# A change to a kernel

A Trainium2 kernel in Tile. Each change is traced through the code before it is run; then its result is given, and at the end why.

## The inputs

From the reference program:

~~~python
D_MODEL = 2048
BATCH = 1
SEQ = 256
DEPTH = 1
CHUNK = 64
PLE_DIM = 256
EPS = 1e-6
ATT_HEAD_DIM = 64
ATT_WIDTH = D_MODEL // 2
ATT_HEADS = ATT_WIDTH // ATT_HEAD_DIM
BAND_CHUNKS = 9
MAX_REL_DIST = 256
GLA_HEADS = 4
GLA_WIDTH = D_MODEL // 2
GLA_DV = GLA_WIDTH // GLA_HEADS
GLA_KEY_WIDTH = GLA_WIDTH // 2
GLA_DK = GLA_KEY_WIDTH // GLA_HEADS
GLA_GATE_RANK = 16
GLA_GATE_TAU = 16.0
MIX_WIDTH = ATT_WIDTH + GLA_WIDTH
IN_SPLITS = (ATT_WIDTH, ATT_WIDTH, ATT_WIDTH,
             GLA_KEY_WIDTH, GLA_KEY_WIDTH,
             GLA_WIDTH, GLA_WIDTH,
             GLA_GATE_RANK)
IN_PROJ_WIDTH = sum(IN_SPLITS)
D_FF = 5632
CONV_WIDTH = 3
HEAD_DIM = 128
ATTN_HEADS = 8
RET_HEADS = 8
ATTN_WIDTH = ATTN_HEADS * HEAD_DIM
RET_WIDTH = RET_HEADS * HEAD_DIM
MIX_WIDTH_2 = ATTN_WIDTH + RET_WIDTH
IN_COLS = 3 * ATTN_WIDTH + 4 * RET_WIDTH
D_FF_2 = -(-(8 * D_MODEL) // (3 * 256)) * 256
MOBA_BLOCK = 256
MOBA_TOPK = 3
MOBA_Q_CHUNK = 32
RET_CHUNK = 128
RMS_EPS = 1e-6
def setup_inputs(seed=0):
    out = dict(first_inputs(seed))
    for name, value in second_inputs(seed + 1).items():
        if name != "x":
            out[name + "_2"] = value
    return out
def setup_inputs(seed=0):
    import zlib
    import numpy as np
    out = dict(_drawn_inputs(seed))
    spreads = {}
    factors = {'b_ffn_conv': 3.295,
     'norm_ple_w': 5.771,
     'q_norm_2': 8.0,
     'k_norm_2': 8.0,
     'g_ret_2': 2.937,
     'g_ple_2': 22.1,
     'b_ple_gate_2': 200.0}
    for name, (base, spread) in spreads.items():
        noise = np.random.default_rng([zlib.crc32(name.encode()), seed]).standard_normal(out[name].shape)
        drawn = base * np.exp(spread * noise) if base else spread * noise
        out[name] = __import__('jax').numpy.asarray(drawn.astype(out[name].dtype))
    for name, factor in factors.items():
        out[name] = (out[name] * factor).astype(out[name].dtype)
    return out
~~~

## The kernel

This version passes the check below. Parts that the changes do not touch are left out, as marked.

~~~python
import numpy as np
import concourse.bass as bass
from concourse import mybir
F32 = mybir.dt.float32
F32R = mybir.dt.float32r
I32 = mybir.dt.int32
AF = mybir.ActivationFunctionType
ALU = mybir.AluOpType
PSUM = bass.MemoryType.PSUM
P = 128
T = 256
D = 2048
KT = D // P
FF = 5632
EPS = 1e-6
FMIN = float(np.finfo(np.float32).min)
NEG = -1e30
MIX_ORDER = (0, 1, 2, 3, 8, 9, 10, 11, 4, 5, 6, 7, 12, 13, 14, 15)
HALVES = ((0, 24), (24, 44))
def weight_plan():
    tiles = []
    full = tuple(range(KT))
    def gemm(n, kts, chunks):
        for ch in chunks:
            for i in range(0, len(kts), n):
                tiles.append((kts[i : i + n], ch))
    def even(name, lo, hi, step):
        return [[(name, c, c + step)] for c in range(lo, hi, step)]
    def wide(name, lo, hi):
        gemm(2, full, even(name, lo, hi, 512))
    def narrow(name, lo, hi, kts=full):
        gemm(4, kts, even(name, lo, hi, 256))
    def ffn(gate, up, off, down):
        for a, b in HALVES:
            gemm(4, full, [[(gate, c * P, c * P + P), (up, off + c * P, off + c * P + P)] for c in range(a, b)])
            narrow(down, 0, D, tuple(range(a, b)))
    def ple(gate, proj):
        for c in range(0, D, 512):
            narrow(gate, c, c + 512)
            gemm(2, (0, 1), even(proj, c, c + 512, 512))
# ... lines 41 to 55 left out
def plan_offsets(tiles):
    out, off = [], 0
    for kts, ch in tiles:
        f = len(kts) * sum(b - a for _, a, b in ch)
        out.append((off, f))
        off += P * f
    return out, off
VEC = [
# ... lines 64 to 68 left out
VOFF = {}
# ... lines 70 to 73 left out
NV = _o
class Net:
    LOADS = 7
    HI = 4
    LO = 3
    def __init__(self, nc, tc, pools, ins, out):
        self.nc, self.tc = nc, tc
        self.sp, self.wp, self.ps = pools
        self.ins, self.out = ins, out
        self.plan = weight_plan()
        self.offs, _ = plan_offsets(self.plan)
        self.i = 0
        self.raw, self.H, self.L = {}, {}, {}
        self.ev, self.side = [], []
        self.done = set()
        self.nacc = 0
        self.forced = []
    def t(self, tag, shape, dt=F32, bufs=1, name=None):
        return self.sp.tile(shape, dt, tag=tag, name=name or tag, bufs=bufs)
    def psum(self, tag, bufs):
        return self.ps.tile([P, 512], F32, tag=tag, name=tag, bufs=bufs)
    def acc(self):
        return self.ps.tile([P, 2, 512], F32, tag="acc", name="acc", bufs=2)
    def sc(self):
        return self.psum("sc", 2)
    def tr(self):
        return self.psum("tr", 1)
    def pv(self):
        return self.psum("pv", 1)
    def cut(self, i, part):
        f = self.offs[i][1]
        return slice(0, f) if part is None else slice(part * f // 2, (part + 1) * f // 2)
    def load(self, i, part=None):
        if i >= len(self.plan):
            return
        off, f = self.offs[i]
        if part in (None, 0):
            self.raw[i] = self.wp.tile([P, 1024], F32, tag="raw", name="raw", bufs=4)
        src = self.ins["weights"][off : off + P * f].rearrange("(p f) -> p f", p=P)
        a = self.cut(i, part)
        self.nc.sync.dma_start(self.raw[i][:, a], src[:, a])
    def split_hi(self, i, part=None):
        if i >= len(self.plan):
            return
        if part in (None, 0):
            self.H[i] = self.wp.tile([P, 1024], F32R, tag="wh", name="wh", bufs=5)
        a = self.cut(i, part)
        self.nc.scalar.activation(self.H[i][:, a], self.raw[i][:, a], AF.Copy)
    def split_lo(self, i, part=None):
        if i >= len(self.plan):
            return
        if part in (None, 0):
            self.L[i] = self.wp.tile([P, 1024], F32R, tag="wl", name="wl", bufs=4)
        a = self.cut(i, part)
        r = self.raw[i]
        if part in (None, 1):
            del self.raw[i]
        self.nc.vector.tensor_sub(self.L[i][:, a], r[:, a], self.H[i][:, a].bitcast(F32))
    def slot(self, nk):
        i = self.i
        self.i += 1
        self.split_hi(i + self.HI)
        self.split_lo(i + self.LO)
        self.load(i + self.LOADS)
        self.tick()
        assert len(self.plan[i][0]) == nk
        return self.H.pop(i), self.L.pop(i), self.offs[i][1] // nk
    def step(self, q, g):
        try:
            next(g)
        except StopIteration:
            q.remove(g)
    def tick(self):
        for g in self.ev[:2]:
            self.step(self.ev, g)
        if self.side:
            self.step(self.side, self.side[0])
    def need(self, key):
        n = 0
        while key not in self.done:
            n += 1
            assert n < 10000 and (self.ev or self.side), key
            self.tick()
        if n:
            self.forced.append((self.i, key, n))
    def freeing(self, c, g):
        for v in g:
            if v:
                self.done.add(("acc", c))
            else:
                yield
        self.done.add(("acc", c))
    def wait(self, key):
        while key not in self.done:
            yield
    def begin_chunk(self):
        c = self.nacc
        self.nacc += 1
        if c >= 2:
            self.need(("acc", c - 2))
        return c, self.acc()
    def mm(self, out, lhsT, rhs, start, stop, **kw):
        self.nc.tensor.matmul(out, lhsT, rhs, start=start, stop=stop, skip_group_check=True, **kw)
    def need_acts(self, acts):
        for a in acts:
            if a[1] is not None:
                self.need(a[1])
    def prod_p(self, acts, outs, apart):
        H, L, w = self.slot(2)
        for b, o in enumerate(outs):
            for k, (x, _) in enumerate(acts):
                sl = slice(k * w + b * P, k * w + b * P + P)
                self.mm(o, H[:, sl], x[:, :T], k == 0 and (apart or b % 2 == 0), False)
                self.mm(o, H[:, sl], x[:, T:], False, False)
                self.mm(o, L[:, sl], x[:, :T], False, k == 1)
    def prod_b(self, acts, acc):
        nk = len(acts)
        for g in range(0, nk, 4):
            self.need_acts(acts[g : g + 4])
            H, L, w = self.slot(4)
            assert w == 256
            for j in range(4):
                x, _ = acts[g + j]
                for b in range(2):
                    sl = slice(j * w + b * P, j * w + b * P + P)
                    self.mm(acc[:, b, :], H[:, sl], x, g + j == 0, False)
                    self.mm(acc[:, b, T:], L[:, sl], x[:, :T], False, g + j == nk - 1)
    def prod_a(self, acts, acc):
        nk = len(acts)
        for g in range(0, nk, 2):
            self.need_acts(acts[g : g + 2])
            H, L, w = self.slot(2)
            for j in range(2):
                x, _ = acts[g + j]
                for t in range(2):
# ... lines 209 to 214 left out
                    self.mm(o, x[:, ls], H[:, sl], False, g + j == nk - 1)
    def join(self, acc, dst):
        m = self.v2(self.t("tq", [P, 512], bufs=2))
        self.nc.scalar.activation(m, acc[:, :, T:], AF.Copy)
        yield
        self.nc.vector.tensor_add(dst, m, acc[:, :, :T])
    def chunk(self, kind, acts, evict):
        c, acc = self.begin_chunk()
        (self.prod_a if kind == "A" else self.prod_b)(acts, acc)
        self.ev.append(self.freeing(c, evict(acc)))
    def v2(self, ap):
        return ap.rearrange("p (b t) -> p b t", b=2)
    def bc2(self, ap):
        return ap.unsqueeze(1).broadcast_to([P, 2, ap.shape[-1]])
    def col(self, name, j):
        o = VOFF[name] + j
        return self.vec[:, o : o + 1]
    def rsqrt(self, y, m, n):
        nc = self.nc
        sh = self.t("nsh", [P, 16], I32, bufs=2)[:, :n]
        tt = self.t("nt", [P, 16], F32, bufs=2)[:, :n]
        nc.vector.tensor_single_scalar(sh, m.bitcast(I32), 1, ALU.logical_shift_right)
        nc.vector.tensor_scalar(y.bitcast(I32), sh, -1.0, float(0x5F3759DF), ALU.mult, ALU.add)
        nc.vector.tensor_scalar(m, m, -0.5, None, ALU.mult)
        for _ in range(3):
            nc.vector.tensor_mul(tt, y, y)
            nc.vector.tensor_mul(tt, tt, m)
            nc.vector.scalar_tensor_tensor(y, tt, 1.5, y, ALU.add, ALU.mult)
    def hi(self, R, j, src, scale):
        self.nc.scalar.activation(R[:, j, 0, :], src, AF.Copy, scale=scale)
    def lo(self, R, j, src, scale):
        self.nc.vector.scalar_tensor_tensor(R[:, j, 1, :], src, scale, R[:, j, 0, :].bitcast(F32), ALU.mult, ALU.subtract)
    def square(self, src, sq, first):
        if first:
            self.nc.scalar.activation(sq, src, AF.Square)
            return None
        s = self.v2(self.t("tq", [P, 512], bufs=2))
        self.nc.scalar.activation(s, src, AF.Square)
        return s
    def square_add(self, sq, s):
        if s is not None:
            self.nc.vector.tensor_add(sq, sq, s)
    def new_sq(self, tag="sq"):
        return self.v2(self.t(tag, [P, 512], bufs=1))
    def region(self, n, name):
        return self.t(f"R{n}", [P, 8, 2, T], F32R, name=name)
    def acts_of(self, regions, n, key):
        return [(regions[k // 8][:, k % 8].rearrange("p a t -> p (a t)"), (key, k)) for k in range(n)]
    def fold(self, sq):
        self.nc.vector.tensor_add(sq[:, 0, :], sq[:, 0, :], sq[:, 1, :])
    def col_sums(self, sq, ss=None, o=0):
        ss = self.pv() if ss is None else ss
        for t in range(2):
            self.mm(ss[:, o + t * P : o + t * P + P], sq[:, 0, t * P : t * P + P], self.ones, o == 0 and t == 0, True)
        return ss[:, o : o + 2 * P : P]
    def spread(self, colv, dst, b=None, o=0):
        b = self.pv() if b is None else b
        for t in range(2):
            self.mm(b[:, o + t * P : o + t * P + P], colv[:, t : t + 1].broadcast_to([P, P]), self.ident, o == 0 and t == 0, True)
        self.nc.scalar.activation(dst, b[:, o : o + T], AF.Copy)
    def row_scale(self, sq, key):
        nc = self.nc
        rc = self.t("rc", [P, 2], bufs=2)
        rb = self.t("rb", [P, T], bufs=2)
        def run():
            self.fold(sq)
            yield
            yield
            ss = self.col_sums(sq)
            m = self.t("nm", [P, 16], bufs=2)[:, :2]
            nc.vector.tensor_scalar(m, ss, 1.0 / D, EPS, ALU.mult, ALU.add)
            self.rsqrt(rc, m, 2)
            yield
            yield
            self.spread(rc, rb)
            self.done.add(key)
            yield
        return rc, rb, run()
    def consts(self):
        nc, ins = self.nc, self.ins
        self.vec = self.t("vec", [P, NV])
        self.ident = self.t("ident", [P, P])
        self.ones = self.t("ones", [P, P])
        nc.gpsimd.memset(self.ones, 1.0)
        nc.scalar.activation(self.ident[:, 0:1], self.ones[:, 0:1], AF.Copy)
        nc.scalar.dma_start(self.vec[:, 0:16], ins["vec"][:, 0:16])
        self.X = self.t("X", [P, KT, T])
    def late_consts(self):
        nc, ins = self.nc, self.ins
        nc.sync.dma_start(self.vec[:, 16:], ins["vec"][:, 16:])
        nc.sync.dma_start(self.ident, ins["ident"])
        self.gmask = self.t("gmask", [P, P], I32)
        nc.sync.dma_start(self.gmask, ins["gmask"])
    def build(self):
        nc = self.nc
        self.consts()
        R = [self.region(0, "h0a"), self.region(1, "h0b")]
        sq = self.new_sq()
        def x_in(k, n):
            nc.sync.dma_start(self.X[:, k : k + n, :], self.ins["xT"][:, k : k + n, :])
        def first(ks):
            for f in (self.hi, self.lo):
                for k in ks:
                    f(R[k // 8], k % 8, self.X[:, k, :], self.col("norm_mix_w", k))
            for k in ks:
                self.done.add(("h", k))
# ... lines 321 to 341 left out
        def rest():
            for q in range(4, 8):
                first([2 * q, 2 * q + 1])
                yield
            s = []
            for q in range(8):
                s.append(self.square(self.X[:, 2 * q : 2 * q + 2, :], sq, q == 0))
                if q % 2:
                    yield
                    while s:
                        self.square_add(sq, s.pop(0))
            yield
            yield from rs
            self.done.add("h_end")
        self.rc, self.rb, rs = self.row_scale(sq, "rs1")
        self.ev.append(rest())
        self.mix1(self.acts_of(R, KT, "h"))
        self.ffn(1)
        self.ple(1)
        self.mix2()
        self.ffn(2)
        self.ple(2)
        assert self.i == len(self.plan)
        while self.ev or self.side:
            self.tick()
    def mix1(self, acts):
        nc = self.nc
        rc, rb = self.rc, self.rb
        R3 = self.t("R3", [P, 2, 8, T], name="qk1")
        qT, kT = R3[:, 0], R3[:, 1]
        vg = self.t("S8b", [P, 2, 1024], name="vg")
        R4 = self.t("R4", [P, 4, 4, T], name="gla")
        gq, gk, ga, gz = (R4[:, i] for i in range(4))
        glr = self.t("glr", [P, 2, 16])
        def scaled_b(dst, scale):
            def ev(acc):
                w = self.t("tU", [P, 2, T + 2], bufs=2, name="w")[:, :, :T]
                yield from self.join(acc, w)
                yield 1
                nc.vector.scalar_tensor_tensor(dst, w, scale, self.bc2(rb), ALU.mult, ALU.mult)
                yield
            return ev
        def scaled_a(dst, c0, w, key=None, extra=None):
            def ev(acc):
                yield from self.wait("rs1")
                for t in range(2):
                    nc.scalar.activation(dst[:, t, c0 : c0 + w], acc[:, t, :w], AF.Copy, scale=rc[:, t : t + 1])
                    if extra is not None:
                        nc.vector.tensor_scalar(extra[:, t, :], acc[:, t, w : w + 16], rc[:, t : t + 1], None, ALU.mult)
                    yield
                if key:
                    self.done.add(key)
            return ev
        def evk(acc):
            yield from scaled_b(gk[:, 2:4], 1.0)(acc)
            self.done.add("gk")
        self.chunk("A", acts, scaled_a(vg, 0, 512))
        self.chunk("A", acts, scaled_a(vg, 512, 256))
        self.chunk("A", acts, scaled_a(vg, 768, 256, "vg", glr))
        st = {}
        self.side.append(self.gla(gq, gk, ga, gz, glr, vg, st))
        for c in range(2):
            self.chunk("B", acts, scaled_b(gq[:, 2 * c : 2 * c + 2], 128 ** -0.5))
        self.chunk("B", acts, scaled_b(gk[:, 0:2], 1.0))
        self.chunk("B", acts, evk)
        for c in range(4):
            self.chunk("B", acts, scaled_b(qT[:, 2 * c : 2 * c + 2], 0.125))
        for c in range(4):
            self.chunk("B", acts, scaled_b(kT[:, 2 * c : 2 * c + 2], 1.0))
        self.need(("go", 3))
        va = self.t("S8b", [P, 2, 1024], name="va")
        Y0 = self.region(2, "y1a")
        Y1 = self.region(4, "y1b")
        self.chunk("A", acts, scaled_a(va, 0, 512))
        self.chunk("A", acts, scaled_a(va, 512, 512, "va"))
        side = self.att1(qT, kT, va, Y0)
        self.side.append(side)
        def evr(c):
            def ev(acc):
                rg = self.t("g4", [P, 2, 512], name="rg")
                for t in range(2):
                    nc.scalar.activation(rg[:, t, :], acc[:, t, :], AF.Silu, scale=rc[:, t : t + 1])
                yield 1
                yield
                o, rs = st["o"], st["rs"]
                for h in range(2):
                    for t in range(2):
                        hh = 2 * c + h
                        seg = o[:, t, hh * 256 : hh * 256 + 256]
                        nc.vector.scalar_tensor_tensor(
                            seg, seg, rs[:, hh * 2 + t : hh * 2 + t + 1], rg[:, t, h * 256 : h * 256 + 256], ALU.mult, ALU.mult)
                yield
                pts = {}
                for h in range(3):
                    if h:
                        hh = 2 * c + h - 1
                        for b in range(2):
                            self.lo(Y1, 2 * hh + b, pts[h - 1][:, b * T : b * T + T], self.col("gla_norm_w", b))
                            self.done.add(("y", 8 + 2 * hh + b))
                        yield
                    if h < 2:
                        hh = 2 * c + h
                        pt = pts[h] = self.sc()
                        for b in range(2):
                            for t in range(2):
                                nc.tensor.transpose(pt[:, b * T + t * P : b * T + t * P + P],
                                                    o[:, t, hh * 256 + b * P : hh * 256 + b * P + P], self.ident)
                        for b in range(2):
                            self.hi(Y1, 2 * hh + b, pt[:, b * T : b * T + T], self.col("gla_norm_w", b))
                        yield
            return ev
        self.chunk("A", acts, evr(0))
        self.chunk("A", acts, evr(1))
        acts_y = self.acts_of([Y0, Y1], KT, "y")
        self.out_proj([acts_y[k] for k in MIX_ORDER], (0, 1), "norm_ffn_w", "f1")
    def out_proj(self, acts, regs, wname, key):
        R = [self.region(r, f"{key}{r}") for r in regs]
        sq = self.new_sq()
        self.hR, self.hkey = R, key
        self.rc, self.rb, rs = self.row_scale(sq, (key, "rs"))
        for c in range(8):
            n, acc = self.begin_chunk()
            self.prod_b(acts, acc)
            self.ev.append(self.ev_resid(n, acc, c, R, sq, wname, key, rs))
    def ev_resid(self, n, acc, c, R, sq, wname, key, rs):
        ks = (2 * c, 2 * c + 1)
        x = self.x_add(n, acc, c)
        for k in ks:
            self.hi(R[k // 8], k % 8, self.X[:, k, :], self.col(wname, k))
        s = self.square(x, sq, c == 0)
        yield
        for k in ks:
            self.lo(R[k // 8], k % 8, self.X[:, k, :], self.col(wname, k))
            self.done.add((key, k))
        self.square_add(sq, s)
        yield
        if c == 7:
            yield from rs
    def x_add(self, n, acc, c):
        x = self.X[:, 2 * c : 2 * c + 2, :]
        self.nc.vector.tensor_add(x, x, acc[:, :, :T])
        self.nc.vector.tensor_add(x, x, acc[:, :, T:])
        self.done.add(("acc", n))
        return x
    def att1(self, qT, kT, va, Y0):
        nc = self.nc
        bias, Pm, PT, st = {}, {}, {}, {}
        late = []
        def fetch(g):
            if g < 8:
                b = self.t("aB", [P, 2, T], bufs=2)
                nc.sync.dma_start(b, self.ins["bias"][:, 2 * g : 2 * g + 2, :])
                nc.gpsimd.memset(b[0:64, :, 192:256], FMIN)
                bias[g] = b
        def scores(h):
            if h % 2 == 0:
                fetch(h // 2 + 1)
            b = bias[h // 2][:, h % 2, :]
            hp, blk = slice((h % 2) * 64, (h % 2) * 64 + 64), h // 2
            s = self.sc()
            self.mm(s[:, 0:128], qT[hp, blk, 0:128], kT[hp, blk, 0:128], True, True)
            self.mm(s[:, 128:384], qT[hp, blk, 128:256], kT[hp, blk, :], True, True)
            late.append(self.softmax(h, s, [b[:, 128:256], b], FMIN, Pm))
        fetch(0)
        yield from self.wait("va")
        for s in range(21):
            while late:
                late.pop(0)()
            if 2 <= s < 18:
                self.turn(s - 2, Pm, PT)
            if s < 16:
                scores(s)
            if 4 <= s < 20:
                h = s - 4
                if h % 2 == 0:
                    st["pv"] = self.pv()
                self.values(h, PT, va, st["pv"][(h % 2) * 64 : (h % 2) * 64 + 64], slice(h * 64, h * 64 + 64))
                if h % 2 == 1:
                    late.append(self.hilo_plain(Y0, h // 2, st["pv"][:, :T], "y"))
            yield
    def softmax(self, h, s, masks, floor, Pm, scale=(None, None)):
        nc = self.nc
        p = self.t("aP", [P, 384], bufs=2)
        st = self.t("ast", [P, 8], bufs=3)
        segs = ((0, 128), (128, 384))
        for i, (a, b) in enumerate(segs):
            nc.vector.tensor_tensor_reduce(p[:, a:b], s[:, a:b], masks[i], 1.0, floor, ALU.add, ALU.max, st[:, i : i + 1])
        if scale[0] is None:
            nc.vector.tensor_scalar(st[:, 2:4], st[:, 0:2], -1.0, None, ALU.mult)
        else:
            for i in range(2):
                nc.vector.tensor_scalar(st[:, 2 + i : 3 + i], st[:, i : i + 1], scale[i], -1.0, ALU.mult, ALU.mult)
        for i, (a, b) in enumerate(segs):
            nc.scalar.activation(p[:, a:b], p[:, a:b], AF.Exp, bias=st[:, 2 + i : 3 + i],
                                 scale=1.0 if scale[i] is None else scale[i], accum_out=st[:, 4 + i : 5 + i])
        Pm[h] = p
        def rest():
            nc.vector.reciprocal(st[:, 6:8], st[:, 4:6])
            for i, (a, b) in enumerate(segs):
                nc.vector.tensor_scalar(p[:, a:b], p[:, a:b], st[:, 6 + i : 7 + i], None, ALU.mult)
        return rest
    def turn(self, h, Pm, PT):
        nc = self.nc
        p = Pm.pop(h)
        t = self.tr()
        for i in range(3):
            nc.tensor.transpose(t[:, i * P : i * P + P], p[:, i * P : i * P + P], self.ident)
        o = self.t("aT", [P, 384], bufs=2)
        nc.scalar.activation(o, t[:, :384], AF.Copy)
        PT[h] = o
    def values(self, h, PT, v, out, cols):
        p = PT.pop(h)
        self.mm(out[:, 0:T], v[:, 0, cols], p[:, 0:256], True, False)
        self.mm(out[:, P:T], v[:, 1, cols], p[:, 256:384], False, True)
    def hilo_plain(self, R, j, src, key):
        nc = self.nc
        raw = self.t("dk", [P, 384], bufs=2, name="aV")[:, :T]
        nc.scalar.activation(raw, src, AF.Copy)
        nc.scalar.activation(R[:, j, 0, :], raw, AF.Copy)
        def rest():
            nc.vector.tensor_sub(R[:, j, 1, :], raw, R[:, j, 0, :].bitcast(F32))
            self.done.add((key, j))
        return rest
    def gla(self, gq, gk, ga, gz, glr, vg, st):
# ... lines 566 to 569 left out
        nc.sync.dma_start(up16, self.ins["up16"])
        yield from self.wait("vg")
        reset = self.t("g4", [P, 1024], name="greset")
        nc.gpsimd.memset(reset, 1.0)
        nc.gpsimd.memset(reset.rearrange("p (c t) -> p c t", t=64)[:, :, 0:1], 0.0)
        pt = self.tr()
# ... lines 576 to 582 left out
        for g in range(2):
            z = self.sc()
            for b in range(2):
                j = 2 * g + b
                self.mm(z[:, b * T : b * T + T], up16[:, j * P : j * P + P], glT, b == 0, True)
            for b in range(2):
                j = 2 * g + b
                nc.vector.tensor_scalar(gz[:, j, :], z[:, b * T : b * T + T], self.col("b_gla_gate", j), None, ALU.add)
        yield
        nc.scalar.activation(af, zf, AF.Abs)
        nc.scalar.activation(af, af, AF.Exp, scale=-1.0)
        yield
        nc.scalar.activation(af, af, AF.Ln, bias=1.0)
        nc.vector.scalar_tensor_tensor(zf, zf, 0.0, af, ALU.min, ALU.subtract)
        yield
        nc.vector.tensor_tensor_scan(af, reset, zf, 0.0, ALU.mult, ALU.add)
# ... lines 599 to 601 left out
        ch = lambda a: a.rearrange("p (c t) -> p c t", t=64)
        nc.scalar.activation(ge, af, AF.Exp, scale=1.0 / 16)
        yield from self.wait("gk")
        nc.vector.tensor_mul(qf, qf, ge)
        nc.vector.tensor_copy(dec.unsqueeze(2), ch(ge)[:, :, 63:64])
        yield
        nc.vector.tensor_sub(ch(zf), ch(af)[:, :, 63:64].broadcast_to([P, 16, 64]), ch(af))
        nc.scalar.activation(ge, af, AF.Exp, scale=-1.0 / 16)
        nc.scalar.activation(zf, zf, AF.Exp, scale=1.0 / 16)
        yield
        nc.vector.tensor_mul(ge, ge, kf)
        yield
        nc.vector.tensor_mul(zf, zf, kf)
        yield
        kinv = ge.rearrange("p (a t) -> p a t", a=4)
        o = self.t("S8a", [P, 2, 1024], name="go")
        ss = self.t("gss", [P, 8])
        rs = self.t("grs", [P, 8])
        st["o"], st["rs"] = o, rs
        ams, kes, Ss = {}, {}, {}
        nc.gpsimd.memset(af, 0.0)
        def first(h):
            am = ams[h] = self.v2(ga[:, h, :])
            kt = self.tr()
            at = self.sc()
            for t in range(2):
                ts = slice(t * P, t * P + P)
                nc.tensor.transpose(kt[:, ts], gz[:, h, ts], self.ident)
                self.mm(at[:, ts], kinv[:, h, ts], gq[:, h, ts], True, True)
            ke = kes[h] = self.t("ty", [P, 512], bufs=3, name="gke")[:, :T]
            nc.scalar.activation(ke, kt[:, :T], AF.Copy)
            nc.vector.copy_predicated(am, self.bc2(self.gmask), self.v2(at[:, :T]))
        def second(h):
# ... lines 635 to 637 left out
            S = Ss[h] = self.t("gS", [P, 3, T])
# ... lines 639 to 677 left out
    def ffn(self, blk):
        nc = self.nc
        hk = self.hkey
        acts = self.acts_of(self.hR, KT, hk)
# ... lines 682 to 684 left out
        key = f"p{blk}"
        for half, (a, b) in enumerate(HALVES):
            G = [self.region(r, f"g{blk}{half}{r}") for r in regs]
# ... lines 688 to 692 left out
            if half:
# ... lines 694 to 696 left out
                R = [self.region(r, f"hp{r}") for r in hn]
# ... lines 698 to 707 left out
    def ev_add(self, n, acc, c):
        self.x_add(n, acc, c)
        yield
    def put_g(self, G, gk, j, src):
        nc = self.nc
        hi, lo = G[j // 8][:, j % 8, 0, :], G[j // 8][:, j % 8, 1, :]
        nc.scalar.activation(hi, src, AF.Copy)
        yield
        nc.vector.tensor_sub(lo, src, hi.bitcast(F32))
        self.done.add((gk, j))
        yield
    def ev_glu1(self, c, cl, G, gk, rb, rskey):
        nc = self.nc
        def ev(acc):
            u = self.t("tU", [P, 2, T + 2], bufs=2)
            nc.gpsimd.memset(u[:, :, 0:2], 0.0)
            v = u[:, :, 2 : T + 2]
            yield from self.join(acc, v)
            yield 1
            yield from self.wait(rskey)
            nc.vector.tensor_mul(v, v, self.bc2(rb))
            y = self.v2(self.t("ty", [P, 512], bufs=3))
            for b in range(2):
                j = b * 44 + c
                nc.scalar.activation(y[:, b, :], u[:, b, 0:T], AF.Identity, scale=self.col("cw0", j), bias=self.col("b_ffn_conv", j))
            yield
            for b in range(2):
                j = b * 44 + c
                nc.vector.scalar_tensor_tensor(y[:, b, :], u[:, b, 1 : T + 1], self.col("cw1", j), y[:, b, :], ALU.mult, ALU.add)
                nc.vector.scalar_tensor_tensor(y[:, b, :], u[:, b, 2 : T + 2], self.col("cw2", j), y[:, b, :], ALU.mult, ALU.add)
            nc.scalar.activation(y[:, 0, :], y[:, 0, :], AF.Gelu_apprx_tanh)
            yield
            nc.vector.tensor_mul(y[:, 1, :], y[:, 0, :], y[:, 1, :])
            yield from self.put_g(G, gk, cl, y[:, 1, :])
        return ev
    def ev_glu2(self, c, cl, G, gk, rb, rskey):
        nc = self.nc
        def ev(acc):
            w = self.v2(self.t("ty", [P, 512], bufs=3))
            yield from self.join(acc, w)
            yield 1
            yield from self.wait(rskey)
            nc.vector.tensor_mul(w, w, self.bc2(rb))
            nc.scalar.activation(w[:, 0, :], w[:, 0, :], AF.Silu)
            yield
            nc.vector.tensor_mul(w[:, 1, :], w[:, 0, :], w[:, 1, :])
            yield from self.put_g(G, gk, cl, w[:, 1, :])
# ... lines 755 to 771 left out
        acts = self.acts_of(self.hR, KT, hk)
# ... lines 773 to 795 left out
    def ev_gate(self, blk, c, sig, rb, rskey):
        nc = self.nc
        def ev(acc):
            s = self.v2(self.t("ty", [P, 512], bufs=3))
            yield from self.join(acc, s)
            yield 1
            yield from self.wait(rskey)
            nc.vector.tensor_mul(s, s, self.bc2(rb))
            if blk == 1:
                nc.scalar.activation(s, s, AF.Sigmoid)
            else:
                for b in range(2):
                    nc.scalar.activation(s[:, b, :], s[:, b, :], AF.Sigmoid, bias=self.col("b_ple_gate_2", 2 * c + b))
            sig.append(s)
            yield
# ... lines 811 to 865 left out
    def mix2(self):
        nc, ins = self.nc, self.ins
        ex = self.ex
        acts = self.acts_of(ex["R"], KT, "m2")
        rf = self.t("rc", [P, 2], bufs=2, name="rf")
        rfb = self.t("rb", [P, T], bufs=2, name="rfb")
        sc = {}
# ... lines 873 to 878 left out
        def prep():
            yield from self.wait(("ple", 1, 3))
            rc = sc["c"] = self.t("rc", [P, 2], bufs=2, name="rc2")
            rb = self.t("rb", [P, T], bufs=2, name="rb2")
            self.fold(ex["sq"])
# ... lines 884 to 892 left out
            nc.vector.tensor_scalar(m[:, 0:2], ss, 1.0 / D, EPS, ALU.mult, ALU.add)
            nc.vector.reciprocal(r2, m[:, 0:2])
            nc.vector.scalar_tensor_tensor(m[:, 2:4], ssw, 1.0 / D, r2, ALU.mult, ALU.mult)
            nc.vector.tensor_scalar(m[:, 2:4], m[:, 2:4], EPS, None, ALU.add)
            self.rsqrt(y, m, 4)
            nc.vector.tensor_copy(rf, y[:, 0:2])
            nc.vector.tensor_mul(rc, y[:, 0:2], y[:, 2:4])
            nc.vector.tensor_mul(r2, rc, rc)
            nc.vector.tensor_scalar(r2, r2, 1.0 / P, None, ALU.mult)
            self.done.add("rs2")
            yield
            yield
            b = self.pv()
            self.spread(rf, rfb, b)
            self.spread(rc, rb, b, T)
            yield
            for i in range(2):
                nc.vector.tensor_mul(tr_[:, i, :], tr_[:, i, :], rb)
            self.done.add("tabR")
            yield
            for j in range(8):
                x = self.X[:, 2 * j : 2 * j + 2, :]
                nc.vector.tensor_mul(x, x, self.bc2(rfb))
                yield
            self.done.add("x2")
        self.side.append(prep())
        R1 = self.t("R1", [P, 2, 8, T], name="aqk")
        R4 = self.t("R4", [P, 2, 8, T], name="rqk")
        rsq = self.t("rsq", [P, 2, 8])
        def ev_norm(c, which):
            def ev(acc):
                yield from self.wait("rs2")
                zs, sqs = [], []
                ss = self.t("rss", [P, 2, 4])
                zs, w = [], None
                for t in range(2):
                    a4 = acc[:, t, :].rearrange("p (h d) -> p h d", h=4)
                    sq = self.t("tq", [P, 512], bufs=2)
                    sqs.append(sq)
                    nc.scalar.activation(sq, acc[:, t, :], AF.Square)
                    if t:
                        nc.vector.tensor_add(zs[0], zs[0], w)
                    z = self.t("ty", [P, 512], bufs=3).rearrange("p (h d) -> p h d", h=4)
                    w = self.t("ty", [P, 512], bufs=3).rearrange("p (h d) -> p h d", h=4)
                    zs.append(z)
                    cs = tabs[:, 2 * which, t, :].unsqueeze(1).broadcast_to([P, 4, P])
                    nc.vector.tensor_mul(z, a4, cs)
                    for h in range(2):
                        a, b = slice(h * 64, h * 64 + 64), slice(64 - h * 64, 128 - h * 64)
                        sn = tabs[:, 2 * which + 1, t, a].unsqueeze(1).broadcast_to([P, 4, 64])
                        nc.vector.tensor_mul(w[:, :, a], a4[:, :, b], sn)
                    yield
                yield 1
                nc.vector.tensor_add(zs[1], zs[1], w)
                for t in range(2):
                    nc.vector.tensor_reduce(ss[:, t, :], sqs[t].rearrange("p (h d) -> p h d", h=4), mybir.AxisListType.X, ALU.add)
                for t in range(2):
                    nc.vector.tensor_scalar(ss[:, t, :], ss[:, t, :], r2[:, t : t + 1], EPS, ALU.mult, ALU.add)
                yield
                rs = self.t("rsk", [P, 2, 4])
                flat = lambda a: a.rearrange("p a b -> p (a b)")
                self.rsqrt(flat(rs), flat(ss), 8)
                for t in range(2):
                    dst = rsq[:, t, 4 * c : 4 * c + 4] if which == 0 else rs[:, t, :]
                    nc.vector.tensor_scalar(dst, rs[:, t, :], sc["c"][:, t : t + 1], 128 ** -0.5 if which == 0 else 1.0, ALU.mult, ALU.mult)
                yield
                for t in range(2):
                    if which:
                        nc.vector.tensor_mul(zs[t], zs[t], rs[:, t, :].unsqueeze(2).broadcast_to([P, 4, P]))
                yield
                yield
                for t in range(2):
                    pt = self.sc()
                    for h in range(4):
                        nc.tensor.transpose(pt[:, h * P : h * P + P], zs[t][:, h, :], self.ident)
                    nc.scalar.activation(R1[:, which, 4 * c : 4 * c + 4, t * P : t * P + P],
                                         pt.rearrange("p (h d) -> p h d", h=4), AF.Copy)
                    yield
            return ev
        def ev_a(dst, c0, key=None):
            def ev(acc):
                yield from self.wait("rs2")
                for t in range(2):
                    nc.scalar.activation(dst[:, t, c0 : c0 + 512], acc[:, t, :], AF.Copy, scale=sc["c"][:, t : t + 1])
                    yield
                if key:
                    self.done.add(key)
            return ev
        def ev_rope(c, which):
            def ev(acc):
                v = self.t("tU", [P, 2, T + 2], bufs=2, name="w")[:, :, :T]
                yield from self.join(acc, v)
                yield 1
                yield from self.wait("tabR")
                z = R4[:, which, 2 * c : 2 * c + 2, :]
                w = self.v2(self.t("ty", [P, 512], bufs=3))
                nc.vector.tensor_mul(z, v, self.bc2(tr_[:, 0, :]))
                yield
                for h in range(2):
                    a, b = slice(h * 64, h * 64 + 64), slice(64 - h * 64, 128 - h * 64)
                    nc.vector.tensor_mul(w[a], v[b], tr_[b, 1, :].unsqueeze(1).broadcast_to([64, 2, T]))
                yield
                nc.vector.tensor_add(z, z, w)
                yield
# ... lines 997 to 1003 left out
        self.chunk("A", acts, ev_a(av, 512, "av"))
        Y0 = self.region(0, "y2a")
        def att():
            yield from self.wait("av")
            yield from self.att2(R1, av, rsq, mask, Y0)
            self.done.add("att2")
        self.side.append(att())
        for w in range(2):
            for c in range(4):
                self.chunk("B", acts, ev_rope(c, w))
        rv = self.t("S8b", [P, 2, 1024], name="rv")
        self.chunk("A", acts, ev_a(rv, 0))
        self.chunk("A", acts, ev_a(rv, 512, "rv"))
        st = {}
        def ret():
            yield from self.ret2(R4, rv, st)
        self.side.append(ret())
        def evg(c):
            def ev(acc):
                rg = self.t("g4", [P, 2, 512], name="rg")
                for t in range(2):
                    nc.scalar.activation(rg[:, t, :], acc[:, t, :], AF.Silu, scale=sc["c"][:, t : t + 1])
                yield 1
                yield
                yield from self.wait(("ro", c))
                o, rs = st["o"], st["rs"]
                for h in range(4):
                    hh = 4 * c + h
                    for t in range(2):
                        seg = o[:, t, hh * P : hh * P + P]
                        nc.vector.scalar_tensor_tensor(seg, seg, rs[:, hh * 2 + t : hh * 2 + t + 1],
                                                       rg[:, t, h * P : h * P + P], ALU.mult, ALU.mult)
                    if h % 2:
                        yield
                yield
                pts = {}
                for g in range(3):
                    if g:
                        for h in range(2):
                            hh = 4 * c + 2 * g - 2 + h
                            self.lo(Y1, hh, pts[g - 1][:, h * T : h * T + T], self.col("g_ret_2", hh))
                            self.done.add(("z", 8 + hh))
                    if g < 2:
                        pt = pts[g] = self.sc()
                        for h in range(2):
                            hh = 4 * c + 2 * g + h
                            for t in range(2):
                                nc.tensor.transpose(pt[:, h * T + t * P : h * T + t * P + P], o[:, t, hh * P : hh * P + P], self.ident)
                        for h in range(2):
                            hh = 4 * c + 2 * g + h
                            self.hi(Y1, hh, pt[:, h * T : h * T + T], self.col("g_ret_2", hh))
                        yield
            return ev
        self.need("att2")
        Y1 = self.region(1, "y2b")
        self.chunk("A", acts, evg(0))
        self.chunk("A", acts, evg(1))
        self.need("x2")
        self.out_proj(self.acts_of([Y0, Y1], KT, "z"), (2, 3), "g_ffn_2", "f2")
    def att2(self, R1, av, rsq, mask, Y0):
        Pm, PT, late = {}, {}, []
        for s in range(13):
            while late:
                late.pop(0)()
            if 2 <= s < 10:
                self.turn(s - 2, Pm, PT)
            if s < 8:
                q, k = R1[:, 0, s], R1[:, 1, s]
                x = self.sc()
                self.mm(x[:, 0:128], q[:, 0:128], k[:, 0:128], True, True)
                self.mm(x[:, 128:384], q[:, 128:256], k[:, :], True, True)
                late.append(self.softmax(s, x, [mask[:, 128:256], mask], NEG, Pm,
                                         (rsq[:, 0, s : s + 1], rsq[:, 1, s : s + 1])))
            if 4 <= s < 12:
                h = s - 4
                o = self.pv()
                self.values(h, PT, av, o, slice(h * P, h * P + P))
                late.append(self.hilo_plain(Y0, h, o[:, :T], "z"))
            yield
    def ret2(self, R4, rv, st):
        nc = self.nc
        o = self.t("S8a", [P, 2, 1024], name="ro")
        ss = self.t("gss2", [P, 16])
        rs = self.t("grs2", [P, 16])
        st["o"], st["rs"] = o, rs
        sT, po = {}, None
        dks = {}
        def fetch(h):
            if h < 8:
                dks[h] = self.t("dk", [P, 384], bufs=2)
                nc.sync.dma_start(dks[h], self.ins["decay"][:, h, :])
        fetch(0)
        yield from self.wait("rv")
        def decayed(h):
            fetch(h + 1)
            dk = dks.pop(h)
            q, k = R4[:, 0, h], R4[:, 1, h]
            s = self.sc()
            self.mm(s[:, 0:256], k[:, 0:128], q[:, :], True, True)
            self.mm(s[:, 256:384], k[:, 128:256], q[:, 128:256], True, True)
            d = self.t("aP", [P, 384], bufs=2, name="sT")
            nc.vector.tensor_mul(d, s[:, :384], dk)
            sT[h] = d
        for h in range(10):
            if h >= 2:
                g = h - 2
                d = sT.pop(g)
                hs = slice(g * P, g * P + P)
                if g % 2 == 0:
                    po = self.pv()
                b = (g % 2) * T
                self.mm(po[:, b : b + P], d[:, 0:128], rv[:, 0, hs], True, True)
                self.mm(po[:, b + P : b + T], d[:, 128:256], rv[:, 0, hs], True, False)
                self.mm(po[:, b + P : b + T], d[:, 256:384], rv[:, 1, hs], False, True)
                if g % 2 == 1:
                    sq = self.t("tq", [P, 512], bufs=2)
                    nc.scalar.activation(sq, po, AF.Square)
                    nc.vector.tensor_reduce(ss[:, 2 * g - 2 : 2 * g + 2], sq.rearrange("p (h d) -> p h d", h=4), mybir.AxisListType.X, ALU.add)
                    for t in range(2):
                        nc.scalar.activation(o[:, t, (g - 1) * P : (g + 1) * P].rearrange("p (h d) -> p h d", h=2),
                                             po.rearrange("p (h t d) -> p h t d", h=2, t=2)[:, :, t, :], AF.Copy)
                if g % 4 == 3:
                    m = self.t("nm", [P, 16], bufs=2)[:, :8]
                    nc.vector.tensor_scalar(m, ss[:, 2 * g - 6 : 2 * g + 2], 1.0 / P, EPS, ALU.mult, ALU.add)
                    self.rsqrt(rs[:, 2 * g - 6 : 2 * g + 2], m, 8)
                    self.done.add(("ro", g // 4))
            if h < 8:
                decayed(h)
            yield
def tables():
# ... lines 1134 to 1137 left out
    def cs(inv):
        ang = (pos[:, None] * inv[None, :]).astype(np.float64)
        return np.cos(ang).astype(f), np.sin(ang).astype(f)
    ca, sa = cs(inv_a)
    C = np.concatenate([ca, ca], 1)
    S = np.concatenate([-sa, sa], 1)
# ... lines 1144 to 1168 left out
        dst = flat[off : off + P * f].reshape(P, n, f // n)
# ... lines 1170 to 1182 left out
    def up(a, n):
        return a.T.reshape(n, P, a.shape[0]).transpose(1, 0, 2)
# ... lines 1185 to 1192 left out
def body(nc, tc, ins, out):
    with tc.tile_pool(name="sp", bufs=1) as sp, tc.tile_pool(name="wp", bufs=1) as wp, \
            tc.tile_pool(name="ps", bufs=1, space=PSUM) as ps:
        with tc.manual_schedule():
            net = Net(nc, tc, (sp, wp, ps), ins, out)
            net.build()
    return net
def kernel(**inputs):
# ... lines 1201 to 1205 left out
    ins = {n: nc.dram_tensor(n, a.shape, mybir.dt.from_np(a.dtype), kind="ExternalInput").ap() for n, a in arrays.items()}
    out = nc.dram_tensor("out", (P, KT, T), F32, kind="ExternalOutput").ap()
# ... lines 1208 to 1213 left out
~~~

## The check

Each version is built for the chip and then run in the instruction-level simulator with its race detector on. The run must end, and the outputs must be finite and agree with the reference within bounds. A version can fail by a data race, a semaphore race, a deadlock, NaN or inf, wrong values, a read of memory that it has not written, or a refusal by the build. The simulator fills memory that was never written with NaN and refuses most reads of bytes that still belong to an earlier tile. Tile gives a tile its slot at its first write; tiles of one tag take their slots in the order in which the code first writes them, while other ready work may be reordered; a deadlock over slots is found when the kernel is built.

## Change 1, to the kernel above

~~~diff
--- before.py
+++ after.py
@@ -351,8 +351,8 @@
                     while s:
                         self.square_add(sq, s.pop(0))
             yield
+            yield
             yield from rs
-            self.done.add("h_end")
         self.rc, self.rb, rs = self.row_scale(sq, "rs1")
         self.ev.append(rest())
         self.mix1(self.acts_of(R, KT, "h"))
@@ -373,12 +373,13 @@
         R4 = self.t("R4", [P, 4, 4, T], name="gla")
         gq, gk, ga, gz = (R4[:, i] for i in range(4))
         glr = self.t("glr", [P, 2, 16])
-        def scaled_b(dst, scale):
+        def scaled_b(dst, scale, key=None):
             def ev(acc):
                 w = self.t("tU", [P, 2, T + 2], bufs=2, name="w")[:, :, :T]
                 yield from self.join(acc, w)
                 yield 1
                 nc.vector.scalar_tensor_tensor(dst, w, scale, self.bc2(rb), ALU.mult, ALU.mult)
+                self.done.add(key)
                 yield
             return ev
         def scaled_a(dst, c0, w, key=None, extra=None):
@@ -407,15 +408,14 @@
         for c in range(4):
             self.chunk("B", acts, scaled_b(qT[:, 2 * c : 2 * c + 2], 0.125))
         for c in range(4):
-            self.chunk("B", acts, scaled_b(kT[:, 2 * c : 2 * c + 2], 1.0))
+            self.chunk("B", acts, scaled_b(kT[:, 2 * c : 2 * c + 2], 1.0, ("kT", c)))
         self.need(("go", 3))
         va = self.t("S8b", [P, 2, 1024], name="va")
         Y0 = self.region(2, "y1a")
         Y1 = self.region(4, "y1b")
-        self.chunk("A", acts, scaled_a(va, 0, 512))
-        self.chunk("A", acts, scaled_a(va, 512, 512, "va"))
-        side = self.att1(qT, kT, va, Y0)
-        self.side.append(side)
+        self.side.append(self.att1(qT, kT, va, Y0))
+        self.chunk("A", acts, scaled_a(va, 0, 512, ("va", 0)))
+        self.chunk("A", acts, scaled_a(va, 512, 512, ("va", 1)))
         def evr(c):
             def ev(acc):
                 rg = self.t("g4", [P, 2, 512], name="rg")
@@ -431,24 +431,24 @@
                         nc.vector.scalar_tensor_tensor(
                             seg, seg, rs[:, hh * 2 + t : hh * 2 + t + 1], rg[:, t, h * 256 : h * 256 + 256], ALU.mult, ALU.mult)
                 yield
-                pts = {}
-                for h in range(3):
-                    if h:
-                        hh = 2 * c + h - 1
-                        for b in range(2):
-                            self.lo(Y1, 2 * hh + b, pts[h - 1][:, b * T : b * T + T], self.col("gla_norm_w", b))
-                            self.done.add(("y", 8 + 2 * hh + b))
-                        yield
-                    if h < 2:
-                        hh = 2 * c + h
-                        pt = pts[h] = self.sc()
-                        for b in range(2):
-                            for t in range(2):
-                                nc.tensor.transpose(pt[:, b * T + t * P : b * T + t * P + P],
-                                                    o[:, t, hh * 256 + b * P : hh * 256 + b * P + P], self.ident)
-                        for b in range(2):
-                            self.hi(Y1, 2 * hh + b, pt[:, b * T : b * T + T], self.col("gla_norm_w", b))
-                        yield
+                pts = []
+                for h in range(2):
+                    hh = 2 * c + h
+                    pt = self.sc()
+                    pts.append(pt)
+                    for b in range(2):
+                        for t in range(2):
+                            nc.tensor.transpose(pt[:, b * T + t * P : b * T + t * P + P],
+                                                o[:, t, hh * 256 + b * P : hh * 256 + b * P + P], self.ident)
+                    for b in range(2):
+                        self.hi(Y1, 2 * hh + b, pt[:, b * T : b * T + T], self.col("gla_norm_w", b))
+                yield
+                for h in range(2):
+                    hh = 2 * c + h
+                    for b in range(2):
+                        self.lo(Y1, 2 * hh + b, pts[h][:, b * T : b * T + T], self.col("gla_norm_w", b))
+                        self.done.add(("y", 8 + 2 * hh + b))
+                yield
             return ev
         self.chunk("A", acts, evr(0))
         self.chunk("A", acts, evr(1))
@@ -503,8 +503,12 @@
             self.mm(s[:, 128:384], qT[hp, blk, 128:256], kT[hp, blk, :], True, True)
             late.append(self.softmax(h, s, [b[:, 128:256], b], FMIN, Pm))
         fetch(0)
-        yield from self.wait("va")
+        yield from self.wait(("kT", 3))
+        yield
+        yield
         for s in range(21):
+            if s >= 4:
+                yield from self.wait(("va", min(s - 4, 15) // 8))
             while late:
                 late.pop(0)()
             if 2 <= s < 18:
@@ -612,6 +616,7 @@
         nc.vector.tensor_mul(ge, ge, kf)
         yield
         nc.vector.tensor_mul(zf, zf, kf)
+        yield
         yield
         kinv = ge.rearrange("p (a t) -> p a t", a=4)
         o = self.t("S8a", [P, 2, 1024], name="go")
@@ -902,6 +907,7 @@
             self.done.add("rs2")
             yield
             yield
+            yield
             b = self.pv()
             self.spread(rf, rfb, b)
             self.spread(rc, rb, b, T)
@@ -1033,26 +1039,25 @@
                         seg = o[:, t, hh * P : hh * P + P]
                         nc.vector.scalar_tensor_tensor(seg, seg, rs[:, hh * 2 + t : hh * 2 + t + 1],
                                                        rg[:, t, h * P : h * P + P], ALU.mult, ALU.mult)
-                    if h % 2:
-                        yield
-                yield
-                pts = {}
-                for g in range(3):
-                    if g:
-                        for h in range(2):
-                            hh = 4 * c + 2 * g - 2 + h
-                            self.lo(Y1, hh, pts[g - 1][:, h * T : h * T + T], self.col("g_ret_2", hh))
-                            self.done.add(("z", 8 + hh))
-                    if g < 2:
-                        pt = pts[g] = self.sc()
-                        for h in range(2):
-                            hh = 4 * c + 2 * g + h
-                            for t in range(2):
-                                nc.tensor.transpose(pt[:, h * T + t * P : h * T + t * P + P], o[:, t, hh * P : hh * P + P], self.ident)
-                        for h in range(2):
-                            hh = 4 * c + 2 * g + h
-                            self.hi(Y1, hh, pt[:, h * T : h * T + T], self.col("g_ret_2", hh))
-                        yield
+                yield
+                pts = []
+                for g in range(2):
+                    pt = self.sc()
+                    pts.append(pt)
+                    for h in range(2):
+                        hh = 4 * c + 2 * g + h
+                        for t in range(2):
+                            nc.tensor.transpose(pt[:, h * T + t * P : h * T + t * P + P], o[:, t, hh * P : hh * P + P], self.ident)
+                    for h in range(2):
+                        hh = 4 * c + 2 * g + h
+                        self.hi(Y1, hh, pt[:, h * T : h * T + T], self.col("g_ret_2", hh))
+                yield
+                for g in range(2):
+                    for h in range(2):
+                        hh = 4 * c + 2 * g + h
+                        self.lo(Y1, hh, pts[g][:, h * T : h * T + T], self.col("g_ret_2", hh))
+                        self.done.add(("z", 8 + hh))
+                yield
             return ev
         self.need("att2")
         Y1 = self.region(1, "y2b")
@@ -1079,6 +1084,7 @@
                 o = self.pv()
                 self.values(h, PT, av, o, slice(h * P, h * P + P))
                 late.append(self.hilo_plain(Y0, h, o[:, :T], "z"))
+            yield
             yield
     def ret2(self, R4, rv, st):
         nc = self.nc
~~~

### Trace

1. The hunks, in order.
 - `rest()` in `build`: one more `yield` before `yield from rs`; key `"h_end"` no longer set.
 - `scaled_b`: optional `key`, added to `done` after the scale.
 - kT chunks set `("kT", c)`.
 - `att1` joins `side` before the two va chunks, which now set `("va", 0)` and `("va", 1)`.
 - `evr`: both `sc` tiles are allocated and copied by `hi`, then both read by `lo` one step later (tag sc, 2 slots, Y1).
 - `att1`: waits for `("kT", 3)`, two yields, then per-step va waits from s=4.
 - `gla` and `prep`: one more `yield` each.
 - `evg`: the same pairing of `sc` tiles; the per-pair yields go.
 - `att2`: two yields per step.

2. `"h_end"`: does anything wait for it? No printed line does. Parts of `build` and `gla` are left out, so this rests on the printed lines. The extra yield delays `rs1` by one tick. `scaled_a` waits for it with `self.wait("rs1")`. `scaled_b` reads `rb` without a wait. The first `scaled_b` chunk has index 3, and `begin_chunk` needs `("acc", 1)`, whose `scaled_a` frees only after `rs1`. `spread(rc, rb)` precedes `self.done.add(key)`, so `rb` is written first in the trace.

3. `self.done.add(key)` with `key=None` puts None in a set, which nothing awaits. In `evk` the call `scaled_b(gk[:, 2:4], 1.0)(acc)` keeps its two arguments. This is harmless.

4. Does `att1` read qT or kT before they are written? `tick` steps `self.ev[:2]` in list order. All `scaled_b` evictions have the same number of steps, and qT and kT 0..2 are appended before kT 3. The key follows the `scalar_tensor_tensor` that writes `dst`. When `("kT", 3)` is set, all eight evictions have been traced, and Tile orders the matmul after the writes.

5. va indices. At step s, `values` uses head s-4 with columns 64(s-4) to 64(s-4)+64. s=4: index 0, columns 0-64. s=11: head 7, columns 448-512, index 0, written by `scaled_a(va, 0, 512, ("va", 0))`. s=12: head 8, columns 512-576, index 1. s=19: head 15, index 1. s=20: min(16,15)//8 = 1, with only late work left. Each key is set after both t halves are written. No part of va is read early. The waits can end too: the va evictions are stepped in `ev`, independently of `side`, and need only `rs1`.

6. Tick count through mix1, with tick 1 the first slot of the first va chunk and `gla` already off the side list. An A chunk takes 16/2 = 8 ticks.
 - kT 3: tick 1 does the join copy, tick 2 the add; then `yield 1` passes through `freeing` and the scale sets the key on tick 2.
 - `att1` passes its wait on tick 2, yields twice, and runs s=0 on tick 4, s=3 on tick 7. s=4 waits.
 - va 0: ticks 1-8; its eviction runs on 9, 10 and sets the key on 11. `ev` precedes `side`, so s=4 runs on 11 and s=11 on 18.
 - va 1: ticks 9-16; eviction 17, 18, key on 19. s=12 runs on 19, s=15 (the last `scores`) on 22, s=20 on 27.
 - evr(0): chunk ticks 17-24, Silu on 25, multiplies on 26, transposes and `hi` on 27, `lo` on 28.

7. The `sc` pair: can a third `sc` tile be traced between the transposes and `lo`? That third tile would wait for `lo`, while its own `tensor_tensor_reduce` on Vector would precede `lo` in the trace: a slot cycle if Vector kept trace order. By step 6 the last `scores` is on tick 22 and the pair is held across tick 27. The side steps on 27 are s=20, which allocates nothing from sc. Slack: `gla` may linger after `("go", 3)` by up to about seven ticks before s=15 reaches tick 27. Its tail is partly left out. Even then `lo` depends only on the traced `hi`, and ready work may be reordered ahead of the blocked reduce; `att1` itself already relies on this, since `turn(s - 2)` takes a third `aT` slot of 2 before `values` of head s-4 is traced. The suspicion closes on the count, with this as backstop.

8. evr(1): its chunk takes ticks 25-32 and its pair comes on about tick 35, after `att1`. `g4` has one slot; evr(0)'s last rg read is on tick 26, before evr(1)'s Silu on 33.

9. `att1` buffers while s=4 is held back: PT holds heads 0 and 1, Pm heads 2 and 3, and the late rest of head 3 runs before its `turn` at s=5. The `aP` tile of head 4 takes the slot of head 2, turned earlier in the same step. The pause changes no order within `att1`. PSUM stays at acc 4 banks, sc 2, tr 1, pv 1, which is the eight that the Trainium skill's page "PSUM — Partial Sum Buffer" gives. The other evictions in flight use no pv; `out_proj`'s `rs` comes after the y keys that `att1` sets.

10. `fetch(0)` now runs earlier: a DMA to `aB`, then a gpsimd memset of columns 192:256 in SBUF. Tile orders the overlap. `side` is first in, first out, so `gla`'s allocations precede it.

11. The yields in `gla` and `prep`. `gla`'s yield sits after two finished writes; `need(("go", 3))` ticks until it gets there. In `prep`, `rs2` is set before the yields, and `rf` and `rc` are written before the later `spread`. `tabR` and `x2` come one tick later, and both have waits, `self.wait("tabR")` and `self.need("x2")`.

12. `att2` with two yields takes 26 ticks in place of 13. Eight B chunks give 32 ticks and the rv chunks 16; if that does not suffice, `self.need("att2")` ticks on. Late closures of step s run at step s+1 as before. pv is copied to `raw` inside the step.

13. The `evg` pair against `decayed`, counting from the first evg slot, with `att` finished. rv's last eviction sets `"rv"` on tick 3, where `ret2` runs h=0. h=5 on tick 8 sets `("ro", 0)`; h=7, the last `decayed`, is on tick 10. evg(0)'s Silu is on 9, the multiplies on 10, the pair on 11, `lo` on 12. The side steps on 11 and 12 are h=8 and h=9, which use pv and tq but no sc. So no third `sc` tile falls inside the pair. If `need("att2")` had to tick, `ret2` starts no later, since `att` leaves the list in that step. evg(1) comes some eight ticks later, after `("ro", 1)` on tick 12.

14. Do the rewritten loops cover the same data? `evr`: hh = 2c+h, blocks 2hh+b, keys 8+2hh+b: 8..15. `evg`: hh = 4c+2g+h, 0..7, keys 8..15. `pts[h]` and `pts[g]` select the tile that `hi` read. `lo` has one PSUM input, and the high half comes from SBUF, so the limit that the same PSUM page sets, one PSUM tensor input per Vector instruction, is kept.

15. Forecast: a pass. The riskiest new access is the pair of `sc` tiles held across a yield. It closes on `if s < 16:` and `if h < 8:`, which end the competing allocations before the pair is written. What remains is the unseen tail of `gla` and any unseen waiter on `"h_end"`.

Verdict before the run: it passes the check (chance of passing: 86 in 100).

### Result

The version passed the check.

## Why change 1 passed

A near version deadlocked:

~~~text
DeadlockException: Deadlock detected!
Tile aT_2155 (needed by I-2156, InstActivation from kernel.py::553) is waiting for a slot of tag 'aT' (without tag= or offset=, a tile's tag is its name) of pool 'sp' (bufs=2); all of that tag's slots are held by aT_2078, aT_2118.
Tile raw_2206 (needed by I-2207, InstDMACopy from kernel.py::114) is waiting for a slot of tag 'raw' (without tag= or offset=, a tile's tag is its name) of pool 'wp' (bufs=4); all of that tag's slots are held by raw_2069, raw_2109, raw_2146, raw_2187.
If the tiles on a line above must be live at the same time, raise bufs= for their tag or give some of them another tag.
  line 1213, in kernel: with _tile.TileContext(nc) as tc:
~~~

From that version to this one:

~~~diff
--- before.py
+++ after.py
@@ -508,4 +508,6 @@
         yield
         for s in range(21):
+            if s >= 4:
+                yield from self.wait(("va", min(s - 4, 15) // 8))
             while late:
                 late.pop(0)()
@@ -516,5 +518,4 @@
             if 4 <= s < 20:
                 h = s - 4
-                yield from self.wait(("va", h // 8))
                 if h % 2 == 0:
                     st["pv"] = self.pv()
~~~

The easiest break is the pause for va inside `att1`. At s=4 `turn` writes a third `aT` tile while tag `aT` has two slots, still holding heads 0 and 1. Head 0's tile is released only by the matmuls of `values`, which need va.

In this version the wait `yield from self.wait(("va", min(s - 4, 15) // 8))` stands at the head of the step. The Scalar writes of va are traced before `turn(2)`, and `values(0)` follows in the same step on TensorE with no yield between, so the slot comes free.

In the near version the wait stood after `turn`. The `aT` copy I-2156 (likely head 2's) was traced, and then several ticks passed. The va evictions and `split_hi` use Scalar too, behind the blocked copy. By the code, a `raw` tile's `split_hi` is traced three slots after its load, so raw_2069 stays held and the load I-2207 waits, as the message says. The needed Scalar work did not overtake I-2156; the blocked order on Scalar is likely, read from the message and code. The slot rule, two held `aT` tiles, is the message's.

On a chip. No chip run of this version is shown, and a pass in the simulator leaves that open.

The trace in hindsight. Steps 5 and 9 put the waits at the right places, but neither says why the wait must precede `turn`; the outcome was reached without that cause. The backstop of step 7 is false: "`att1` itself already relies on this", meaning ready work moved ahead of a blocked instruction. The third `aT` slot is freed by TensorE matmuls traced in the same step, whose va is already written by earlier Scalar work; the near run shows no overtaking saved it. Step 15 therefore rests on the `sc` pair and misses the `aT` slot. The recounted ticks hold: s=4 on 11, s=15 on 22, the pair on 27 and 28. The pass settles the doubts about `"h_end"` and the left-out tail of `gla`.

To carry over. When a wait is moved into a software-pipelined generator, check that no tile needing a slot is written before the wait while that slot's release lies after it, above all if the awaited work runs on the same engine as the blocked write.
